# Attention probability buffers widened from three to four slots, with the score, softmax and transpose loops on PE, DVE and ACT re-skewed to run one unit further ahead

A Trainium2 kernel in raw Bass, reviewed for correctness before it was run.

## The reference

~~~python
import math
import jax, jax.numpy as jnp
from jax import lax
import numpy as np
D_MODEL = 1024
BATCH = 1
SEQ = 512
DEPTH = 1
DEC_BATCH = 1
DEC_SEQ = 512
PAST_LEN = 128
HEAD_DIM = 64
N_HEADS = 8
N_KV_HEADS = 2
GROUP = N_HEADS // N_KV_HEADS
WINDOW = 128
BLOCK = 128
NUM_BUCKETS = 32
MAX_DISTANCE = 128
F_GROUPS = 4
F_CH = 128
ATTN_W = N_HEADS * HEAD_DIM
FOUR_W = F_GROUPS * F_CH
MIX_W = ATTN_W + FOUR_W
Q_COLS = ATTN_W
KV_COLS = N_KV_HEADS * HEAD_DIM
IN_COLS = Q_COLS + 2 * KV_COLS + FOUR_W
D_FF = 2816
CONV_W = 3
EPS = 1e-5
ALPHA = (2.0 * DEPTH) ** 0.25
BETA = (8.0 * DEPTH) ** -0.25
kernel_name = "hybrid_swa_fnet_convffn_encoder"
def layer_norm(x, g, b):
    xf = x.astype(jnp.float32)
    mu = jnp.mean(xf, axis=-1, keepdims=True)
    var = jnp.mean(jnp.square(xf - mu), axis=-1, keepdims=True)
    y = (xf - mu) * lax.rsqrt(var + EPS) * g.astype(jnp.float32) + b.astype(jnp.float32)
    return y.astype(x.dtype)
def rms_norm(x, g):
    xf = x.astype(jnp.float32)
    y = xf * lax.rsqrt(jnp.mean(jnp.square(xf), axis=-1, keepdims=True) + EPS) * g.astype(jnp.float32)
    return y.astype(x.dtype)
def t5_bucket(rel):
    nb = NUM_BUCKETS // 2
    ret = jnp.where(rel > 0, nb, 0)
    n = jnp.abs(rel)
    max_exact = nb // 2
    nf = jnp.maximum(n, 1).astype(jnp.float32)
    large = max_exact + (jnp.log(nf / max_exact) / math.log(MAX_DISTANCE / max_exact)
                         * (nb - max_exact)).astype(jnp.int32)
    large = jnp.minimum(large, nb - 1)
    return ret + jnp.where(n < max_exact, n, large)
def windowed_gqa(q, k, v, rel_table, sink):
    B, S, H, hd = q.shape
    nblk = S // BLOCK
    nkeys = 3 * BLOCK
    pad = ((0, 0), (BLOCK, BLOCK), (0, 0), (0, 0))
    kp = jnp.pad(k, pad)
    vp = jnp.pad(v, pad)
    qb = q.reshape(B, nblk, BLOCK, N_KV_HEADS, GROUP, hd).transpose(1, 0, 2, 3, 4, 5)
    band_rel = (jnp.arange(nkeys, dtype=jnp.int32)[None, :] - BLOCK) - jnp.arange(BLOCK, dtype=jnp.int32)[:, None]
    in_window = jnp.abs(band_rel) <= WINDOW
    bias = rel_table[t5_bucket(band_rel)].astype(jnp.float32)
    bias = bias.transpose(2, 0, 1).reshape(N_KV_HEADS, GROUP, BLOCK, nkeys)
    sink_f = sink.astype(jnp.float32).reshape(N_KV_HEADS, GROUP, 1)
    scale = HEAD_DIM ** -0.5
    def one_block(args):
        q_blk, i = args
        start = i * BLOCK
        k_blk = lax.dynamic_slice_in_dim(kp, start, nkeys, axis=1)
        v_blk = lax.dynamic_slice_in_dim(vp, start, nkeys, axis=1)
        kpos = start - BLOCK + jnp.arange(nkeys, dtype=jnp.int32)
        valid = in_window & ((kpos >= 0) & (kpos < S))[None, :]
        logits = jnp.einsum('bqkgd,bjkd->bkgqj', q_blk, k_blk,
                            preferred_element_type=jnp.float32) * scale + bias
        logits = jnp.where(valid, logits, -jnp.inf)
        m = jnp.maximum(jnp.max(logits, axis=-1), sink_f)
        p = jnp.exp(logits - m[..., None])
        denom = jnp.sum(p, axis=-1) + jnp.exp(sink_f - m)
        probs = p / denom[..., None]
        out = jnp.einsum('bkgqj,bjkd->bqkgd', probs, v_blk.astype(jnp.float32))
        return out.astype(q.dtype)
    out = lax.map(one_block, (qb, jnp.arange(nblk, dtype=jnp.int32)))
    return out.transpose(1, 0, 2, 3, 4, 5).reshape(B, S, H * hd)
def fourier_mix(u, w_f):
    B, S, _ = u.shape
    ug = u.reshape(B, S, F_GROUPS, F_CH).astype(jnp.float32)
    z = jnp.fft.fftn(ug, axes=(1, 3), norm="ortho").real
    y = jnp.einsum('bsgc,gcd->bsgd', z, w_f.astype(jnp.float32))
    return y.reshape(B, S, FOUR_W).astype(u.dtype)
def conv_ffn(x, w_up, conv_w, conv_b, w_down):
    h = x @ w_up
    C = h.shape[-1]
    h = lax.conv_general_dilated(h, conv_w.reshape(CONV_W, 1, C).astype(h.dtype),
                                 window_strides=(1,), padding='SAME',
                                 dimension_numbers=('NWC', 'WIO', 'NWC'),
                                 feature_group_count=C) + conv_b
    a, u = jnp.split(h, 2, axis=-1)
    return (jax.nn.gelu(a, approximate=False) * u) @ w_down
def encoder_layer(x, rel_table, w_in, sink, w_f, g_attn, g_four, w_o,
                  ln1_g, ln1_b, w_up, conv_w, conv_b, w_down, ln2_g, ln2_b):
    B, S, _ = x.shape
    h = x @ w_in
    q, k, v, f = jnp.split(h, [Q_COLS, Q_COLS + KV_COLS, Q_COLS + 2 * KV_COLS], axis=-1)
    q = q.reshape(B, S, N_HEADS, HEAD_DIM)
    k = k.reshape(B, S, N_KV_HEADS, HEAD_DIM)
    v = v.reshape(B, S, N_KV_HEADS, HEAD_DIM)
    attn = windowed_gqa(q, k, v, rel_table, sink)
    four = fourier_mix(f, w_f)
    mix = jnp.concatenate([rms_norm(attn, g_attn), rms_norm(four, g_four)], axis=-1) @ w_o
    x = layer_norm(ALPHA * x + mix, ln1_g, ln1_b)
    x = layer_norm(ALPHA * x + conv_ffn(x, w_up, conv_w, conv_b, w_down), ln2_g, ln2_b)
    return x
def encode(x, ln_in_g, ln_in_b, rel_table, w_in, attn_sink, w_fourier, g_attn, g_fourier,
           w_o, ln1_g, ln1_b, w_up, conv_w, conv_b, w_down, ln2_g, ln2_b):
    x = layer_norm(x, ln_in_g, ln_in_b)
    for l in range(DEPTH):
        x = encoder_layer(x, rel_table, w_in[l], attn_sink[l], w_fourier[l], g_attn[l], g_fourier[l],
                          w_o[l], ln1_g[l], ln1_b[l], w_up[l], conv_w[l], conv_b[l], w_down[l],
                          ln2_g[l], ln2_b[l])
    return x
def setup_inputs(seed: int = 0) -> dict:
    key = jax.random.key(seed)
    ks = jax.random.split(key, 24)
    f32 = jnp.float32
    nrm = lambda k, shape, s: jax.random.normal(k, shape, f32) * s
    w_qk = nrm(ks[2], (DEPTH, D_MODEL, Q_COLS + KV_COLS), D_MODEL ** -0.5)
    w_v = nrm(ks[3], (DEPTH, D_MODEL, KV_COLS), BETA * D_MODEL ** -0.5)
    w_fin = nrm(ks[4], (DEPTH, D_MODEL, FOUR_W), D_MODEL ** -0.5)
    return {
        "x_prompt": nrm(ks[0], (BATCH, SEQ, D_MODEL), 1.0),
        "x_sample": nrm(ks[1], (DEC_BATCH, DEC_SEQ, D_MODEL), 1.0),
        "ln_in_g": 1.0 + nrm(ks[5], (D_MODEL,), 0.05),
        "ln_in_b": nrm(ks[6], (D_MODEL,), 0.02),
        "rel_table": nrm(ks[7], (NUM_BUCKETS, N_HEADS), 0.5),
        "w_in": jnp.concatenate([w_qk, w_v, w_fin], axis=-1),
        "attn_sink": nrm(ks[8], (DEPTH, N_HEADS), 0.5),
        "w_fourier": nrm(ks[9], (DEPTH, F_GROUPS, F_CH, F_CH), BETA * F_CH ** -0.5),
        "g_attn": 1.0 + nrm(ks[10], (DEPTH, ATTN_W), 0.05),
        "g_fourier": 1.0 + nrm(ks[11], (DEPTH, FOUR_W), 0.05),
        "w_o": nrm(ks[12], (DEPTH, MIX_W, D_MODEL), BETA * MIX_W ** -0.5),
        "ln1_g": 1.0 + nrm(ks[13], (DEPTH, D_MODEL), 0.05),
        "ln1_b": nrm(ks[14], (DEPTH, D_MODEL), 0.02),
        "w_up": nrm(ks[15], (DEPTH, D_MODEL, 2 * D_FF), D_MODEL ** -0.5),
        "conv_w": nrm(ks[16], (DEPTH, CONV_W, 2 * D_FF), CONV_W ** -0.5),
        "conv_b": nrm(ks[17], (DEPTH, 2 * D_FF), 0.02),
        "w_down": nrm(ks[18], (DEPTH, D_FF, D_MODEL), BETA * D_FF ** -0.5),
        "ln2_g": 1.0 + nrm(ks[19], (DEPTH, D_MODEL), 0.05),
        "ln2_b": nrm(ks[20], (DEPTH, D_MODEL), 0.02),
    }
def reference(x_prompt, x_sample, ln_in_g, ln_in_b, rel_table, w_in, attn_sink, w_fourier,
              g_attn, g_fourier, w_o, ln1_g, ln1_b, w_up, conv_w, conv_b, w_down, ln2_g, ln2_b):
    y_prompt = encode(x_prompt, ln_in_g, ln_in_b, rel_table, w_in, attn_sink, w_fourier, g_attn,
                      g_fourier, w_o, ln1_g, ln1_b, w_up, conv_w, conv_b, w_down, ln2_g, ln2_b)
    y_sample = encode(x_sample, ln_in_g, ln_in_b, rel_table, w_in, attn_sink, w_fourier, g_attn,
                      g_fourier, w_o, ln1_g, ln1_b, w_up, conv_w, conv_b, w_down, ln2_g, ln2_b)
    return (y_prompt, y_sample)
_drawn_inputs = setup_inputs
def setup_inputs(seed=0):
    import zlib
    import numpy as np
    out = dict(_drawn_inputs(seed))
    spreads = {}
    factors = {'attn_sink': 27.461,
     'g_attn': 3.241,
     'g_fourier': 3.343,
     'ln1_b': 2.73,
     'conv_b': 6.542,
     'ln2_b': 2.95}
    for name, (base, spread) in spreads.items():
        noise = np.random.default_rng([zlib.crc32(name.encode()), seed]).standard_normal(out[name].shape)
        drawn = base * np.exp(spread * noise) if base else spread * noise
        out[name] = __import__('jax').numpy.asarray(drawn.astype(out[name].dtype))
    for name, factor in factors.items():
        out[name] = (out[name] * factor).astype(out[name].dtype)
    return out
~~~

## The kernel before

This version passed the check below.

Parts that the change does not touch are left out, as marked.

~~~python
import math
from contextlib import ExitStack
import numpy as np
import concourse.bass as bass
from concourse import mybir
F32 = mybir.dt.float32
F32R = mybir.dt.float32r
ALU = mybir.AluOpType
ACT = mybir.ActivationFunctionType
P = 128
D = 1024
SEQ = 512
NSEQ = 2
KT = D // P
TT = NSEQ * SEQ // P
TB = SEQ // P
HD = 64
HEADS = 8
KV = 2
GRP = HEADS // KV
ATTN_W = HEADS * HD
FG = 4
BUCKETS = 32
WINDOW = 128
D_FF = 2816
FT = D_FF // P
EPS = 1e-5
ALPHA = 2.0 ** 0.25
QK_SCALE = HD ** -0.5
NEG = -1e30
RELS = 512
ORDER = (0, 2, 1, 3)
UNITS = NSEQ * TB * KV
TILES = 6
KTILE, VTILE = 0, 1
FCOL = ATTN_W + 256
# ... lines 37 to 45 left out
PAIRS = ((0, 0), (1, 0), (0, 1), (1, 1), (2, 0), (2, 1), (3, 0), (3, 1))
def unit(n):
    return (*PAIRS[n // 2], n % 2)
STAT_BLOCKS, NORM_BLOCKS = (2, 4, 5, 6), (3, 5, 6, 7)
WO_UNITS = (3, 4, 10, 12)
def key_blocks(blk):
    return [kb for kb in (blk - 1, blk, blk + 1) if 0 <= kb < TB]
def pt_before(n):
    return sum(len(key_blocks(unit(v)[0])) for v in range(n))
def thirds_before(n):
    return sum(1 for v in range(n) if len(key_blocks(unit(v)[0])) == 3)
def qk_count(j):
    b, i = divmod(j, TILES)
    return b * 6 + (2 if i == KTILE else i + 1)
X_BANKS = (6, 7, 4, 5)
# ... lines 61 to 63 left out
BLOCK = {1: 3, 2: 4, 3: 2, 4: 6, 5: 5, 6: 0, 7: 1}
BANK = {1: 0, 6: 0, 7: 0, 4: 0, 5: 1, 3: 1, 2: 2}
UP_BANKS = ((4, 1, 5), (0, 3, 2))
PLAIN = 2
PLAIN_BANKS = ((4, 5, 1, 6), (0, 2, 3, 7))
PAIRED = 18
QUADS = PAIRED // 2
CHUNK = 3
STEPS = 7 * (QUADS // CHUNK)
SLOTS = 5
LAST = FT - PAIRED
DOWN_BANKS = ((6, 7, 4, 5), (1, 0, 2, 3))
X11, X12, X22, S1, S2, S3, S4 = range(7)
B11, B21, B22, T1, T2, T3, T4 = range(7)
TSUM = {T1: 0, T2: 1, T3: 2, T4: 3}
PRODUCTS = ((X11, B11, True, True), (X12, B21, False, True), (S2, T2, False, False), (S1, T1, False, True),
            (S3, T3, True, False), (S4, B22, False, False), (X22, T4, True, False))
TARGETS = ((0, 0, 1), (0, 0, 1), (0, 1, -1), (4, 1, 1), (4, 1, -1), (0, 1, 1), (4, 0, 1))
# ... lines 82 to 90 left out
GROUPS = [(t, h) for h in range(2) for t in range(TB)] + [(t, h) for t in range(TB, TT) for h in range(2)]
# ... lines 92 to 98 left out
def build(nc, x_prompt, x_sample, ln_in_g, ln_in_b, rel_table, w_in, attn_sink, w_fourier, g_attn,
# ... lines 100 to 102 left out
    KB = 1024
# ... lines 104 to 108 left out
    R = 43 * KB + 768
    small = {"at": 40 * KB}
    def keep(name, shape):
        t = at(name, shape, F32, small["at"])
        small["at"] += (4 * int(np.prod(shape[1:])) + 31) // 32 * 32
        assert small["at"] <= R
        return t
    ident = keep("ident", [P, P])
    vec = keep("vec", [P, 40])
    taps = keep("taps", [P, 2, 88])
    bn = keep("bn", [P, 2, 2, 6])
    mv = keep("mv", [P, TT, 2])
    ve = keep("ve", [P, TT])
    rstd = keep("rstd", [P, TT])
    nmr = keep("nmr", [P, TT])
    arstd = keep("arstd", [P, TT])
    anmr = keep("anmr", [P, TT])
    half_neg = keep("half_neg", [P, TT])
    one_neg = keep("one_neg", [P, GRP])
    ones = keep("ones", [P, 1])
    sink8 = keep("sink8", [P, HEADS])
    nsink8 = keep("nsink8", [P, HEADS])
    negm = keep("negm", [P, 3, GRP])
    rowsum = keep("rowsum", [P, 3, GRP])
    rden = keep("rden", [P, 3, GRP])
    vf = keep("vf", [P, TT])
    rf = keep("rf", [P, TT])
    va = keep("va", [P, TT])
    ra = keep("ra", [P, TT])
    xh0 = at("xh0", [P, KT, SEQ], F32R, 71424)
    xl0 = at("xl0", [P, KT, SEQ], F32R, 154368)
    xh1 = at("xh1", [P, KT, SEQ], F32R, 137984)
    xl1 = at("xl1", [P, KT, SEQ], F32R, 55040)
    wir = at("wir", [P, 4, SEQ], F32, 8192)
    wil = at("wil", [P, 4, SEQ], F32R, 8192)
    wih = at("wih", [P, 4, SEQ], F32R, 187136)
    war = at("war", [P, KT, SEQ], F32, 87808)
    wal = at("wal", [P, KT, SEQ], F32R, 87808)
    wah = at("wah", [P, KT, SEQ], F32R, 44800)
    yA = at("yA", [P, 2, SEQ], F32, 124672)
    tr_raw = at("tr_raw", [P, 768], F32, 131840)
    ch_raw = at("ch_raw", [P, 2, P], F32, 38944)
    wf_raw = at("wf_raw", [P, FG, P], F32, 176896)
    ch_hi = at("ch_hi", [P, 2, P], F32R, 35872)
    ch_lo = at("ch_lo", [P, 2, P], F32R, 170752)
# ... lines 154 to 173 left out
    Xh1 = at("Xh1", [P, 4, FG, P], F32R, 8192)
    Fh = at("Fh", [P, 512], F32R, 171776)
    Fl = at("Fl", [P, 512], F32R, 175872)
    odd_rows = [at("odd_rows0", [P, 256], F32, 19456), at("odd_rows1", [P, 256], F32, 20544)]
    mixed = [at("mixed0", [P, 514], F32, 193248), at("mixed1", [P, 514], F32, 169696)]
    sqw = at("sqw", [P, SEQ], F32, 102144)
    sqF = at("sqF", [P, NSEQ, SEQ], F32, 179968)
    sqN = at("sqN", [P, NSEQ, SEQ], F32, 124672)
    st_hi = at("st_hi", [P, 2, KT, P], F32R, 108288)
    st_raw = at("st_raw", [P, 2, KT, P], F32, 116480)
    st_lo = at("st_lo", [P, 2, KT, P], F32R, 116480)
    q00 = at("q00", [P, GRP, SEQ], F32R, 0)
    q01 = at("q01", [P, GRP, SEQ], F32R, 203520)
    kh0 = at("kh0", [P, KV, SEQ], F32R, 104192)
    kl0 = at("kl0", [P, KV, SEQ], F32R, 87808)
    vz0 = at("vz0", [P, TB, P], F32, 128768)
    q10 = at("q10", [P, GRP, SEQ], F32R, 187136)
    q11 = at("q11", [P, GRP, SEQ], F32R, 163584)
    kh1 = at("kh1", [P, KV, SEQ], F32R, 199424)
    kl1 = at("kl1", [P, KV, SEQ], F32R, 195328)
    vz1 = at("vz1", [P, TB, P], F32, 134912)
    vst = at("vst", [P, SEQ], F32, 91904)
    bias8 = at("bias8", [P, HEADS, 3 * P], F32, 26688)
    prob = at("prob", [P, 3, GRP, 3 * P + 1], F32, 8192)
    pT = [at("pT0", [P, 2, 3, GRP * P], F32, 171776), at("pT1", [P, 2, 3, GRP * P], F32, 91904)]
    sqa = at("sqa", [P, GRP * P], F32, 69376)
    sqA = at("sqA", [P, NSEQ, SEQ], F32, 124672)
    resid = at("resid", [P, TB, D], F32, 87808)
    woh0F = at("woh0F", [P, 4, 512], F32R, 52992)
    wor0F = at("wor0F", [P, 4, 512], F32, 61184)
    wol0F = at("wol0F", [P, 4, 512], F32R, 61184)
    woh0A = at("woh0A", [P, 4, 512], F32R, 204544)
    wor0A = at("wor0A", [P, 4, 512], F32, 163584)
    wol0A = at("wol0A", [P, 4, 512], F32R, 163584)
    woh1F = at("woh1F", [P, 4, 512], F32R, 171776)
    wor1F = at("wor1F", [P, 4, 512], F32, 188160)
    wol1F = at("wol1F", [P, 4, 512], F32R, 188160)
    woh1A = at("woh1A", [P, 4, 512], F32R, 179968)
    wor1A = at("wor1A", [P, 4, 512], F32, 196352)
    wol1A = at("wol1A", [P, 4, 512], F32R, 196352)
    mfh0 = at("mfh0", [P, FG, SEQ], F32R, 71424)
    mfl0 = at("mfl0", [P, FG, SEQ], F32R, 79616)
    mah0 = at("mah0", [P, GRP, SEQ], F32R, 116480)
    mal0 = at("mal0", [P, GRP, SEQ], F32R, 108288)
    mfh1 = at("mfh1", [P, FG, SEQ], F32R, 155392)
# ... lines 219 to 221 left out
    U = [at(f"U{s}", [P, 3, SEQ], F32, R + (0, 158)[s] * KB) for s in range(2)]
# ... lines 223 to 241 left out
    SLOT_KB = ((22, 28, 34, 40), (46, 60, 92, 52), (68, 74, 80, 86), (130, 136, 142, 148), (0, 6, 12, 154))
    ga_raw, ga_lo, ga_hi, db_raw, db_lo, db_hi = [[at(f"{n}{i}", [P, CHUNK, 512], dt, R + o[k] * KB) for i, o in enumerate(SLOT_KB)] for n, dt, k in (
        ("ga_raw", F32, 0), ("ga_lo", F32R, 0), ("ga_hi", F32R, 1), ("db_raw", F32, 2), ("db_lo", F32R, 2), ("db_hi", F32R, 3))]
    LAST_KB = ((46, 60, 92, 52), (68, 72, 76, 80), (84, 88, 130, 134), (138, 142, 146, 150))
    g_raw, g_lo, g_hi, d_raw, d_lo, d_hi = [[at(f"{n}{i}", [P, D], dt, R + o[k] * KB) for i, o in enumerate(LAST_KB)] for n, dt, k in (
        ("g_raw", F32, 0), ("g_lo", F32R, 0), ("g_hi", F32R, 1), ("d_raw", F32, 2), ("d_lo", F32R, 2), ("d_hi", F32R, 3))]
    x1_dram = nc.dram_tensor("x1_scratch", [TT, P, D], F32)
    g_dram = nc.dram_tensor("g_scratch", [LAST, P, NSEQ * SEQ], F32)
    gs_dram = nc.dram_tensor("gs_scratch", [7, P, QUADS, 512], F32)
    ts_dram = nc.dram_tensor("ts_scratch", [4, P, QUADS, 512], F32)
    rel_dram = nc.dram_tensor("rel_scratch", [HEADS, P, RELS], F32)
    xh, xl = [xh0, xh1], [xl0, xl1]
    u, Xl, Xh = [u0, u1], [Xl0, Xl1], [Xh0, Xh1]
    XSLOT = (3, 0, 4, 2)
    qs, kh, kl, vz = [[q00, q01], [q10, q11]], [kh0, kh1], [kl0, kl1], [vz0, vz1]
    mfh, mfl, mah, mal = [mfh0, mfh1], [mfl0, mfl1], [mah0, mah1], [mal0, mal1]
    woh, wol, wor = [woh0F, woh0A, woh1F, woh1A], [wol0F, wol0A, wol1F, wol1A], [wor0F, wor0A, wor1F, wor1A]
    with ExitStack() as ctx:
        ps = ctx.enter_context(nc.psum_tensor("ps", [P, 8, 512], F32))
        def sem(name):
            return ctx.enter_context(nc.semaphore(name))
# ... lines 263 to 286 left out
        bf_done, X_hi_done, X_lo_done, s1_ps, f_hi, f_lo, s2_ps, odd_out, four_out, mf_lo, sq_done, sqf_done, ss_ps, var_mix, rstd_mix = [sem(n) for n in (
            "bf_done", "X_hi_done", "X_lo_done", "s1_ps", "f_hi", "f_lo", "s2_ps", "odd_out", "four_out", "mf_lo", "sq_done", "sqf_done", "ss_ps",
            "var_mix", "rstd_mix")]
        s_ps, logit_done, sink_set, ex_done, p_ready, pt_ps, pt_out, pt_third, pv_done, o_sq, o_lo, sqa_done = [
            sem(n) for n in ("s_ps", "logit_done", "sink_set", "ex_done", "p_ready", "pt_ps", "pt_out", "pt_third", "pv_done", "o_sq",
                             "o_lo", "sqa_done")]
        wo_hi, wo_lo, wf_ps, wa_ps, w_free, gb_ready, xn_ready, x0_ready, x1T_ps, y1_done, x1_lo = [sem(n) for n in (
# ... lines 294 to 323 left out
        def _(sp):
# ... lines 325 to 396 left out
            for j in range(4 * (QUADS // CHUNK)):
                start_weight_sum(j)
            sp.wait_ge(logit_done, GRP * UNITS)
            load_wo(1)
            load_wo(2)
            sp.dma_start(gain_bc[:], ln_in_g.partition_broadcast(P)).then_inc(gb_in, 16)
            sp.dma_start(bias_bc[:], ln_in_b.partition_broadcast(P)).then_inc(gb_in, 16)
            load_wo(3)
            sp.wait_ge(pv_done, UNITS // 2)
            for t in range(TT):
                dst = resid[:, t, :] if t < TB else acc[:, t, :]
# ... lines 408 to 504 left out
        def _(pool):
# ... lines 506 to 540 left out
                pool.tensor_tensor(s[:, 0], s[:, 0], s[:, 1], ALU.subtract).then_inc(bf_done, 1)
            def four_squares(b, g):
                pool.wait_ge(sq_done, b * FG + g + 1)
                if g > 1:
                    pool.wait_ge(sqf_done, b * 3 + g - 1)
                if g < FG - 1:
                    pool.tensor_tensor(sqF[:, b, :], sqF[:, b, :], sqw[:], ALU.add).then_inc(sqf_done, 1)
                else:
                    pool.tensor_tensor(sqN[:, b, :], sqF[:, b, :], sqw[:], ALU.add).then_inc(sqf_done, 1)
            for t in range(TB):
                first_norm(t)
            for t in range(TB, TT):
                ln_rstd(t, 0)
            butterfly(0)
            butterfly(1)
            for g in range(1, FG):
                four_squares(0, g)
            four_squares(1, 1)
            def set_sink(n):
                kv = unit(n)[2]
                pool.tensor_scalar(prob[:, n % 3, :, 0:1], nsink8[:, kv * GRP:(kv + 1) * GRP].unsqueeze(2), 1.0, 1.0,
                                   ALU.mult, ALU.mult).then_inc(sink_set, 1)
            pool.wait_ge(sink_ready, 1)
            pool.wait_ge(s1_ps, NSEQ * FG)
            for n in range(3):
                set_sink(n)
            for g in range(2, FG):
                four_squares(1, g)
            def normalise(n):
                blk, b, kv = unit(n)
                s = n % 3
                width = len(key_blocks(blk)) * P
                pool.wait_ge(ex_done, GRP * (n + 1))
                chain.mark(pool.tensor_tensor(rden[:, s, :], rowsum[:, s, :], one_neg[:], ALU.pow))
                chain.settle()
                for j in range(GRP):
                    pool.tensor_scalar(prob[:, s, j, 1:1 + width], prob[:, s, j, 1:1 + width], rden[:, s, j:j + 1], 1.0,
                                       ALU.mult, ALU.mult).then_inc(p_ready, 1)
                if n + 3 < UNITS:
                    set_sink(n + 3)
            def attn_squares(e):
                blk, b = PAIRS[e]
                pool.wait_ge(o_sq, e + 1)
                chain.mark(pool.tensor_tensor(sqa[:, 0:256], sqa[:, 0:256], sqa[:, 256:512], ALU.add))
                chain.settle()
                pool.tensor_tensor(sqA[:, b, blk * P:(blk + 1) * P], sqa[:, 0:P], sqa[:, P:256], ALU.add).then_inc(sqa_done, 1)
            for s in range(-2, UNITS + 4):
                if s + 2 < UNITS:
                    normalise(s + 2)
                if s >= 5 and s % 2:
                    attn_squares((s - 5) // 2)
                if s == 0:
                    pool.wait_ge(var_mix, 1)
                    pool.tensor_tensor(rf[:], vf[:], half_neg[:], ALU.pow).then_inc(rstd_mix, 1)
            pool.wait_ge(var_mix, 2)
            pool.tensor_tensor(ra[:], va[:], half_neg[:], ALU.pow).then_inc(rstd_mix, 1)
            def residual(dst):
                chain.mark(pool.tensor_tensor(dst, dst, gain_bc[:], ALU.mult))
                chain.settle()
                pool.tensor_tensor(dst, dst, bias_bc[:], ALU.add).then_inc(x0_ready, 1)
# ... lines 601 to 640 left out
        def _(pe):
# ... lines 642 to 645 left out
            pe.wait_ge(first_in, 16 * 3)
            pe.transpose(ps[:, 4, 0:16], rows_a[:], ident[0:16, 0:16]).then_inc(setup_ps, 1)
            def keep_clock(n):
                for _ in range(n):
                    pe.transpose(ps[:, 3, 0:P], ident[:], ident[:])
            def turn_first():
                for t, ks, idle in ((0, range(4), 10), (1, range(4), 8), (2, range(1), 6), (3, range(1), 2), (2, range(1, 4), 0), (3, range(1, 4), 0)):
# ... lines 653 to 657 left out
                    for k in ks:
                        if t == 0 and k == 2:
                            pe.wait_ge(setup_out, 1)
                        last = pe.transpose(ps[:, X_BANKS[k], t * P:(t + 1) * P], acc[:, t, k * P:(k + 1) * P], ident[:])
                        if t == TB - 1:
                            last.then_inc(xT_ps, 1)
            def turn_x(b, k):
# ... lines 665 to 670 left out
                for t in range(TB):
                    last = pe.transpose(ps[:, x_bank(i), t * P:(t + 1) * P], acc[:, b * TB + t, k * P:(k + 1) * P], ident[:])
                last.then_inc(xT_ps, 1)
            def four_in(b, k):
# ... lines 675 to 693 left out
            def four_first():
# ... lines 695 to 704 left out
                last.then_inc(f_mm, 1)
            def project(j, h):
                b, i = divmod(j, TILES)
                bank = 4 + j % 2
# ... lines 709 to 722 left out
            def turn_values(b):
# ... lines 724 to 727 left out
                for kb in range(TB):
                    last = pe.transpose(ps[:, bank, kb * P:(kb + 1) * P], vst[:, kb * P:(kb + 1) * P], ident[:])
                last.then_inc(v_ps, 1)
            def turn_rows():
                pe.wait_ge(setup_in, 16 * 15)
                pe.wait_ge(u_out, TB)
                pe.transpose(ps[:, 1, 0:24], rows_b[:], ident[0:24, 0:24])
                for r in range(2):
                    last = pe.transpose(ps[:, 1, 64 + r * 88:152 + r * 88], tap_rows[:, r, :], ident[0:88, 0:88])
                last.then_inc(setup_ps, 1)
            def channel_products():
# ... lines 739 to 754 left out
            for j in range(4):
                for h in range(2):
                    project(j, h)
                    turn_x(1, 2 * j + h)
                    if (j, h) == (2, 0):
# ... lines 760 to 765 left out
            for j in range(4, 6):
                for h in range(2):
                    project(j, h)
            for k in range(KT):
                four_in(1, k)
# ... lines 771 to 797 left out
            def four_square_sums():
# ... lines 799 to 804 left out
                last.then_inc(ss_ps, 1)
            def scores(n, j):
                blk, b, kv = unit(n)
                kbs = key_blocks(blk)
                s = GRP * n + j
                keys = slice(kbs[0] * P, (kbs[-1] + 1) * P)
# ... lines 811 to 818 left out
                if s >= 3:
                    pe.wait_ge(logit_done, s - 2)
                elif s == 2:
                    pe.wait_ge(four_out, 3 * 7)
                out, rows = ps[:, s % 3, 0:len(kbs) * P], qs[b][kv][:, j, blk * P:(blk + 1) * P]
                pe.matmul(out, rows, kh[b][:, kv, keys], start=True, stop=False)
                pe.matmul(out, rows, kl[b][:, kv, keys], start=False, stop=True).then_inc(s_ps, 1)
            def turned(n, i):
                if i < 2:
                    pe.wait_ge(pt_out, 2 * n + i + 1)
                else:
                    pe.wait_ge(pt_third, thirds_before(n + 1))
            def turn_probs(n, i):
                if i == 0:
                    pe.wait_ge(p_ready, 4 * n + 4)
                    if n == 0:
                        pe.wait_ge(qk_lo, qk_count(10))
                        pe.wait_ge(four_out, 3 * 8)
                if i < 2 and n:
                    turned(n - 1, i)
                elif i == 2 and thirds_before(n):
                    pe.wait_ge(pt_third, thirds_before(n))
                if n == 2 and i == 2:
                    pe.wait_ge(qk_lo, 12)
                for j in range(GRP):
                    last = pe.transpose(ps[:, 3 + i, j * P:(j + 1) * P], prob[:, n % 3, j, 1 + i * P:1 + (i + 1) * P], ident[:])
                last.then_inc(pt_ps, 1)
            def weigh_pair(e, blocks):
                blk, b = PAIRS[e]
                kbs = key_blocks(blk)
                if e == 0:
                    pe.wait_ge(vz_out, 2)
                    pe.wait_ge(var_mix, 1)
                elif e == 1:
                    pe.wait_ge(mf_lo, 8)
                    pe.wait_ge(sq_done, 8)
                elif blocks[0] == 0:
                    pe.wait_ge(o_sq, e - 1)
                    pe.wait_ge(o_lo, e - 1)
                for i in blocks:
                    turned(2 * e + 1, i)
                    for kv in range(KV):
                        n, rows = 2 * e + kv, slice(kv * HD, (kv + 1) * HD)
                        last = pe.matmul(ps[rows, 6 + e % 2, :], vz[b][:, kbs[i], rows], pT[n % 4 // 2][:, n % 2, i, :],
                                         start=i == 0, stop=i == len(kbs) - 1)
                if blocks[-1] == len(kbs) - 1:
                    last.then_inc(pv_done, 1)
            def out_four(g):
                t, h = GROUPS[g]
                b, tok = t // TB, slice(t % TB * P, (t % TB + 1) * P)
                if g == 0:
                    pe.wait_ge(pt_third, thirds_before(12))
                elif g == 1:
                    pe.wait_ge(logit_done, 63)
                elif g == 2:
                    pe.wait_ge(logit_done, 64)
                else:
                    pe.wait_ge(w_free, max(g - 2, 2))
# ... lines 877 to 881 left out
            def out_attn(g):
                t, h = GROUPS[g]
                b, tok = t // TB, slice(t % TB * P, (t % TB + 1) * P)
                if g < 3:
                    pe.wait_ge(pt_out, 2 * UNITS)
                    pe.wait_ge(logit_done, 64)
                    pe.wait_ge(o_lo, PAIRS.index((t % TB, b)) + 1)
                elif g == 3:
# ... lines 890 to 903 left out
            to_freq(0)
            project(6, 0)
            to_freq(1)
            to_channels(0)
            project(6, 1)
            to_freq(2)
            to_channels(1)
            project(7, 0)
            to_freq(3)
            to_channels(2)
            project(7, 1)
            to_freq(4)
            to_channels(3)
            project(8, 0)
            turn_values(1)
            to_freq(5)
            to_channels(4)
            project(8, 1)
            to_freq(6)
            to_channels(5)
            to_freq(7)
            project(9, 0)
            to_channels(6)
            project(9, 1)
            to_channels(7)
            for j in range(3):
                scores(0, j)
            project(10, 0)
            scores(0, 3)
            scores(1, 0)
            scores(1, 1)
            project(10, 1)
            scores(1, 2)
            scores(1, 3)
            project(11, 0)
            four_square_sums()
            project(11, 1)
            for n in range(UNITS):
                if n >= UNITS - 2:
                    out_four(n - UNITS + 2)
                for j in range(GRP):
                    if n + 2 < UNITS:
                        scores(n + 2, j)
                    if 1 <= j <= len(key_blocks(unit(n)[0])):
                        turn_probs(n, j - 1)
                if n >= 2:
                    blocks = range(len(key_blocks(PAIRS[n // 2 - 1][0])))
                    weigh_pair(n // 2 - 1, blocks[-1:] if n % 2 else blocks[:-1])
            weigh_pair(UNITS // 2 - 1, range(2))
            out_four(2)
            out_attn(0)
            attn_square_sums()
            out_attn(1)
            out_attn(2)
            def turn_x1(b, k):
                i = b * KT + (SEQ1.index(k) if b else k)
                if i == 0:
                    pe.wait_ge(var_mix, 2)
                if i % KT == 0:
                    pe.wait_ge(norm_dve, 3 + TB + TB * (b + 1))
                if i >= 2:
                    pe.wait_ge(y1_done, i - 1)
                for t in range(TB):
                    last = pe.transpose(ps[:, 6 + i % 2, t * P:(t + 1) * P], acc[:, b * TB + t, k * P:(k + 1) * P], ident[:])
                last.then_inc(x1T_ps, 1)
            for g in range(3, 16):
                out_four(g)
                for k in X1_BLOCKS.get(g, ()):
                    turn_x1(0, k)
                out_attn(g)
# ... lines 974 to 1093 left out
        def _(dve):
# ... lines 1095 to 1179 left out
            dve.wait_ge(setup_in, 16 * 15)
            dve.tensor_scalar(nsink8[:], sink8[:], -1.0, None, ALU.mult).then_inc(sink_ready, 1)
            by_head = tab[:].unsqueeze(2).to_broadcast([BUCKETS + 1, HEADS, P // HEADS])
            chain.mark(dve.tensor_scalar(tabr_hi[:].rearrange("k (h r) -> k h r", h=HEADS), by_head, 1.0, None, ALU.mult))
            chain.mark(dve.tensor_scalar(hot_r[:], hot[:], 1.0, None, ALU.mult))
# ... lines 1185 to 1263 left out
            st_low(9)
            freq_low(5)
            four_low(3)
            four_mix(4)
            proj_low(8)
            freq_low(6)
            four_low(4)
            four_mix(5)
            st_low(10)
            zero_keys(1, (1,))
            freq_low(7)
            four_low(5)
            four_mix(6)
            proj_low(9)
            def logits(n, j):
                blk, b, kv = unit(n)
                kbs = key_blocks(blk)
                width = len(kbs) * P
                first = (kbs[0] - blk + 1) * P
                h = kv * GRP + j
                if n >= 3 and j == 0:
                    dve.wait_ge(pt_ps, pt_before(n - 2))
                dve.wait_ge(s_ps, GRP * n + j + 1)
                dve.tensor_tensor_reduce(prob[:, n % 3, j, 1:1 + width], ps[:, (GRP * n + j) % 3, 0:width],
                                         bias8[:, h, first:first + width], -1.0, nsink8[:, h:h + 1],
                                         ALU.add, ALU.min, negm[:, n % 3, j:j + 1]).then_inc(logit_done, 1)
            def probs_out(n, i):
                dve.wait_ge(pt_ps, pt_before(n) + i + 1)
                if n >= 4:
                    dve.wait_ge(pv_done, (n - 4) // 2 + 1)
                dve.tensor_scalar(pT[n % 4 // 2][:, n % 2, i, :], ps[:, 3 + i, :], 1.0, None, ALU.mult).then_inc(pt_out, 1)
            def attn_low(e):
                blk, b = PAIRS[e]
                dve.wait_ge(o_sq, e + 1)
                cols = slice(blk * P, (blk + 1) * P)
                lo_part(mal[b][:, :, cols], ps[:, 6 + e % 2, :].rearrange("p (j q) -> p j q", j=GRP), mah[b][:, :, cols], o_lo)
            def wo_low(p, k):
                dve.wait_ge(wo_hi, 4 * p + k + 1)
                gain = V_GMIX + (4 if p % 2 == 0 else 0) + k
                dve.scalar_tensor_tensor(out=wol[p][:, k, :], in0=wor[p][:, k, :], scalar=vec[:, gain:gain + 1], in1=f32(woh[p][:, k, :]),
                                         op0=ALU.mult, op1=ALU.subtract).then_inc(wo_lo, 1)
            dve.wait_ge(bias_in, 16 * HEADS)
            dve.wait_ge(sink_ready, 1)
            for j in range(GRP):
                logits(0, j)
                if j == 2:
                    four_mix(7)
            logits(1, 0)
            logits(1, 1)
            four_low(6)
            st_low(11)
            four_low(7)
            proj_low(10)
            logits(1, 2)
            logits(1, 3)
            dve.wait_ge(ss_ps, 1)
            dve.tensor_scalar(vf[:], ps[:, 6, 0:TT], 1.0 / (FG * P), EPS, ALU.mult, ALU.add).then_inc(var_mix, 1)
            for n in range(UNITS):
                for j in range(GRP):
                    if n + 2 < UNITS and j < 2:
                        logits(n + 2, j)
                    if n + 2 < UNITS and j == 1:
                        logits(n + 2, 2)
                        logits(n + 2, 3)
                    if 1 <= j <= 2:
                        probs_out(n, j - 1)
                if n == 0:
                    proj_low(11)
                if n >= 5 and n % 2:
                    attn_low((n - 5) // 2)
                if n - 1 in WO_UNITS:
                    wo_low(0, WO_UNITS.index(n - 1))
                if n == UNITS - 1:
                    for k in range(4):
                        wo_low(1, k)
                    attn_low(UNITS // 2 - 2)
            attn_low(UNITS // 2 - 1)
            for k in range(4):
                wo_low(2, k)
            dve.wait_ge(ss_ps, 2)
            dve.tensor_scalar(va[:], ps[:, 7, 0:TT], 1.0 / ATTN_W, EPS, ALU.mult, ALU.add).then_inc(var_mix, 1)
            def out_add(g):
                t, h = GROUPS[g]
                cols = slice(512 * h, 512 * h + 512)
                dve.wait_ge(wf_ps, g + 1)
                if g == 0:
                    dve.wait_ge(rstd_mix, 1)
                    dve.wait_ge(rstd_mix, 2)
                    dve.wait_ge(gb_ready, 1)
# ... lines 1353 to 1637 left out
        def _(act):
            def copy(out, in_, done=None, scale=1.0):
                ins = act.activation(out, in_, ACT.Copy, scale=scale) if scale != 1.0 else act.activation(out, in_, ACT.Copy)
                if done is not None:
                    ins.then_inc(done, 1)
                return ins
            act.dma_start(ident[:], identity).then_inc(first_in, 16)
            act.dma_start(rows_a[0:8, :], ln_in_g.rearrange("(k p) -> k p", p=P)).then_inc(first_in, 16)
            act.dma_start(rows_a[8:16, :], ln_in_b.rearrange("(k p) -> k p", p=P)).then_inc(first_in, 16)
            def norm_x(t, cols):
                act.wait_ge(nmr_ready, t + 1)
                act.activation(acc[:, t, cols], acc[:, t, cols], ACT.Identity, bias=nmr[:, t:t + 1], scale=rstd[:, t:t + 1]).then_inc(norm_act, 1)
            def wi_high(m):
                act.wait_ge(wi_in[m % KT], 16 * (m // KT + 1))
# ... lines 1652 to 1662 left out
            def x_pass(b, k):
                i = b * KT + k
                act.wait_ge(xT_ps, i + 1)
                gain, bias = vec[:, V_LNIN_G + k:V_LNIN_G + k + 1], vec[:, V_LNIN_B + k:V_LNIN_B + k + 1]
                act.activation(xh[b][:, k, :], ps[:, x_bank(i), :], ACT.Identity, bias=bias, scale=gain).then_inc(x_hi, 1)
                if i >= 2:
                    act.wait_ge(x_lo, i - 1)
                act.activation(yA[:, k % 2, :], ps[:, x_bank(i), :], ACT.Identity, bias=bias, scale=gain).then_inc(y_done, 1)
            def proj_high(j):
                b, i = divmod(j, TILES)
                act.wait_ge(proj_ps, j + 1)
# ... lines 1674 to 1706 left out
            x_pass(1, 0)
            proj_high(0)
            x_pass(1, 1)
            x_pass(1, 2)
            st_high(2)
            proj_high(1)
            x_pass(1, 3)
            x_pass(1, 4)
# ... lines 1715 to 1718 left out
            values_out(0)
            proj_high(2)
            x_pass(1, 5)
            x_pass(1, 6)
# ... lines 1723 to 1727 left out
            copy(ab_hi[:].rearrange("p g c d -> p c g d"), ps[:, 2:4, :].rearrange("p c (g d) -> p c g d", g=FG), setup_out)
            proj_high(3)
            x_pass(1, 7)
            st_high(5)
# ... lines 1732 to 1734 left out
            act.dma_start(rel_dram[:].rearrange("h (r c) x -> (h r) c x", c=HEADS),
                          rel8[:].unsqueeze(1).to_broadcast([P, HEADS, RELS])).then_inc(rel_out, 16)
            proj_high(4)
            for m in range(8, 12):
                wi_high(m)
            copy(tr_hi[:], tr_raw[:], set_hi)
            proj_high(5)
            def x_parts_high(b):
                for i, ready in ((2, 1), (3, 3), (0, 5), (1, 6)):
# ... lines 1744 to 1773 left out
            odd_high(0)
            proj_high(6)
            x_parts_high(1)
            four_high(0)
# ... lines 1778 to 1782 left out
            odd_high(2)
            proj_high(7)
            four_high(2)
            freq_high(4)
# ... lines 1787 to 1789 left out
            values_out(1)
            freq_high(5)
            odd_high(4)
            proj_high(8)
            four_high(4)
            freq_high(6)
            odd_high(5)
            st_high(10)
            four_high(5)
            freq_high(7)
            odd_high(6)
            proj_high(9)
            four_high(6)
            odd_high(7)
            def exp(n, j):
                blk, b, kv = unit(n)
                width = len(key_blocks(blk)) * P
                act.wait_ge(logit_done, GRP * n + j + 1)
                if j == 0:
                    act.wait_ge(sink_set, n + 1)
                act.activation(prob[:, n % 3, j, 0:1 + width], prob[:, n % 3, j, 0:1 + width], ACT.Exp, bias=negm[:, n % 3, j:j + 1], scale=-1.0,
                               accum_out=rowsum[:, n % 3, j:j + 1]).then_inc(ex_done, 1)
            def probs_third(n):
                act.wait_ge(pt_ps, pt_before(n) + 3)
                if n >= 4:
                    act.wait_ge(pv_done, (n - 4) // 2 + 1)
                copy(pT[n % 4 // 2][:, n % 2, 2, :], ps[:, 5, :], pt_third)
            def attn_high(e):
                blk, b = PAIRS[e]
                act.wait_ge(pv_done, e + 1)
                copy(mah[b][:, :, blk * P:(blk + 1) * P], ps[:, 6 + e % 2, :].rearrange("p (j q) -> p j q", j=GRP))
                if e:
                    act.wait_ge(sqa_done, e)
                act.activation(sqa[:], ps[:, 6 + e % 2, :], ACT.Square).then_inc(o_sq, 1)
            def wo_high(p, k):
                if k == 0:
                    act.wait_ge(wo_in[p], 32)
                gain = V_GMIX + (4 if p % 2 == 0 else 0) + k
                act.activation(woh[p][:, k, :], wor[p][:, k, :], ACT.Copy, scale=vec[:, gain:gain + 1]).then_inc(wo_hi, 1)
            for j in range(GRP):
                exp(0, j)
            st_high(11)
            four_high(7)
            exp(1, 0)
            exp(1, 1)
            proj_high(10)
            exp(1, 2)
            exp(1, 3)
            for n in range(UNITS):
                for j in range(GRP):
                    if n + 2 < UNITS:
                        exp(n + 2, j)
                    if j == 2 and len(key_blocks(unit(n)[0])) == 3:
                        probs_third(n)
                if n == 0:
                    proj_high(11)
                if n >= 4 and n % 2 == 0:
                    attn_high(n // 2 - 2)
                if n in WO_UNITS:
                    wo_high(0, WO_UNITS.index(n))
                elif n == UNITS - 1:
                    for k in range(4):
                        wo_high(1, k)
                    attn_high(UNITS // 2 - 2)
            attn_high(UNITS // 2 - 1)
            def residual_norm(t):
                act.wait_ge(x_in[t], 32)
                dst = resid[:, t, :] if t < TB else acc[:, t, :]
                act.activation(dst, dst, ACT.Identity, bias=anmr[:, t:t + 1], scale=arstd[:, t:t + 1]).then_inc(xn_ready, 1)
            for k in range(4):
                wo_high(2, k)
            act.wait_ge(gb_in, 32)
            copy(bias_bc[:], bias_bc[:], gb_ready, ALPHA)
            for k in range(4):
                wo_high(3, k)
            act.wait_ge(anmr_ready, 1)
            for t in range(TT):
                residual_norm(t)
            def x1_pass(b, k):
                i = b * KT + (SEQ1.index(k) if b else k)
                act.wait_ge(x1T_ps, i + 1)
                gain, bias = vec[:, V_LN1_G + k:V_LN1_G + k + 1], vec[:, V_LN1_B + k:V_LN1_B + k + 1]
                high = x1h0[:, k, :] if b == 0 else b12h[:, k, :] if k < 4 else b22h[:, k - 4, :]
                act.activation(high, ps[:, 6 + i % 2, :], ACT.Identity, bias=bias, scale=gain)
                act.activation(y1[b][:, k, :], ps[:, 6 + i % 2, :], ACT.Identity, bias=bias, scale=gain).then_inc(y1_done, 1)
            def plain_high(v, part):
                if part == 0:
# ... lines 1877 to 1911 left out
            def centre(v, src, part, b):
                col = v + part * FT
                act.activation(hc[:, part, b, :], src, ACT.Identity, bias=taps[:, 1, col + 2 * FT:col + 2 * FT + 1],
                               scale=taps[:, 0, col + 2 * FT:col + 2 * FT + 1]).then_inc(hc_ready, 1)
            def gelu(v, b):
                act.wait_ge(conv_done, 4 * v + ((1, 3)[b] if v < PLAIN else (1, 4)[b]))
# ... lines 1918 to 2047 left out
_INS = ["x_prompt", "x_sample", "ln_in_g", "ln_in_b", "rel_table", "w_in", "attn_sink", "w_fourier", "g_attn",
        "g_fourier", "w_o", "ln1_g", "ln1_b", "w_up", "conv_w", "conv_b", "w_down", "ln2_g", "ln2_b"]
def kernel(**inputs):
# ... lines 2051 to 2058 left out
    args = [nc.dram_tensor(name, a.shape, mybir.dt.from_np(a.dtype), kind="ExternalInput").ap() for name, a in arrays.items()]
    outs = [nc.dram_tensor(name, (1, SEQ, D), F32, kind="ExternalOutput").ap() for name in ("out_prompt", "out_sample")]
# ... lines 2061 to 2064 left out
~~~

## The change

The change lets scores, logits and exponentials run three units ahead of the probability transposes instead of two, so that PE waits less on the softmax chain. A fourth probability buffer `prob3` takes the space freed by moving `vz1`, and `negm`, `rowsum` and `rden` grow to four slots. The PE, DVE and ACT loops become `for m in range(UNITS + 1)` with `n = m - 1`: front-end work uses `m + 2` and back-end work uses `n`. The second half of `project(11)` and the first three `out_four` groups are placed as filler work inside the PE loop.

~~~diff
--- before.py
+++ after.py
@@ -127,11 +127,11 @@
     one_neg = keep("one_neg", [P, GRP])
     ones = keep("ones", [P, 1])
     sink8 = keep("sink8", [P, HEADS])
     nsink8 = keep("nsink8", [P, HEADS])
-    negm = keep("negm", [P, 3, GRP])
-    rowsum = keep("rowsum", [P, 3, GRP])
-    rden = keep("rden", [P, 3, GRP])
+    negm = keep("negm", [P, 4, GRP])
+    rowsum = keep("rowsum", [P, 4, GRP])
+    rden = keep("rden", [P, 4, GRP])
     vf = keep("vf", [P, TT])
     rf = keep("rf", [P, TT])
     va = keep("va", [P, TT])
     ra = keep("ra", [P, TT])
@@ -190,12 +190,14 @@
     q10 = at("q10", [P, GRP, SEQ], F32R, 187136)
     q11 = at("q11", [P, GRP, SEQ], F32R, 163584)
     kh1 = at("kh1", [P, KV, SEQ], F32R, 199424)
     kl1 = at("kl1", [P, KV, SEQ], F32R, 195328)
-    vz1 = at("vz1", [P, TB, P], F32, 134912)
+    vz1 = at("vz1", [P, TB, P], F32, 184064)
     vst = at("vst", [P, SEQ], F32, 91904)
     bias8 = at("bias8", [P, HEADS, 3 * P], F32, 26688)
     prob = at("prob", [P, 3, GRP, 3 * P + 1], F32, 8192)
+    prob3 = at("prob3", [P, GRP, 3 * P + 1], F32, 130816)
+    probs = [prob[:, 0], prob[:, 1], prob[:, 2], prob3[:]]
     pT = [at("pT0", [P, 2, 3, GRP * P], F32, 171776), at("pT1", [P, 2, 3, GRP * P], F32, 91904)]
     sqa = at("sqa", [P, GRP * P], F32, 69376)
     sqA = at("sqA", [P, NSEQ, SEQ], F32, 124672)
     resid = at("resid", [P, TB, D], F32, 87808)
@@ -557,28 +559,28 @@
                 four_squares(0, g)
             four_squares(1, 1)
             def set_sink(n):
                 kv = unit(n)[2]
-                pool.tensor_scalar(prob[:, n % 3, :, 0:1], nsink8[:, kv * GRP:(kv + 1) * GRP].unsqueeze(2), 1.0, 1.0,
+                pool.tensor_scalar(probs[n % 4][:, :, 0:1], nsink8[:, kv * GRP:(kv + 1) * GRP].unsqueeze(2), 1.0, 1.0,
                                    ALU.mult, ALU.mult).then_inc(sink_set, 1)
             pool.wait_ge(sink_ready, 1)
             pool.wait_ge(s1_ps, NSEQ * FG)
-            for n in range(3):
+            for n in range(4):
                 set_sink(n)
             for g in range(2, FG):
                 four_squares(1, g)
             def normalise(n):
                 blk, b, kv = unit(n)
-                s = n % 3
+                s = n % 4
                 width = len(key_blocks(blk)) * P
                 pool.wait_ge(ex_done, GRP * (n + 1))
                 chain.mark(pool.tensor_tensor(rden[:, s, :], rowsum[:, s, :], one_neg[:], ALU.pow))
                 chain.settle()
                 for j in range(GRP):
-                    pool.tensor_scalar(prob[:, s, j, 1:1 + width], prob[:, s, j, 1:1 + width], rden[:, s, j:j + 1], 1.0,
+                    pool.tensor_scalar(probs[s][:, j, 1:1 + width], probs[s][:, j, 1:1 + width], rden[:, s, j:j + 1], 1.0,
                                        ALU.mult, ALU.mult).then_inc(p_ready, 1)
-                if n + 3 < UNITS:
-                    set_sink(n + 3)
+                if n + 4 < UNITS:
+                    set_sink(n + 4)
             def attn_squares(e):
                 blk, b = PAIRS[e]
                 pool.wait_ge(o_sq, e + 1)
                 chain.mark(pool.tensor_tensor(sqa[:, 0:256], sqa[:, 0:256], sqa[:, 256:512], ALU.add))
@@ -840,9 +842,9 @@
                     pe.wait_ge(pt_third, thirds_before(n))
                 if n == 2 and i == 2:
                     pe.wait_ge(qk_lo, 12)
                 for j in range(GRP):
-                    last = pe.transpose(ps[:, 3 + i, j * P:(j + 1) * P], prob[:, n % 3, j, 1 + i * P:1 + (i + 1) * P], ident[:])
+                    last = pe.transpose(ps[:, 3 + i, j * P:(j + 1) * P], probs[n % 4][:, j, 1 + i * P:1 + (i + 1) * P], ident[:])
                 last.then_inc(pt_ps, 1)
             def weigh_pair(e, blocks):
                 blk, b = PAIRS[e]
                 kbs = key_blocks(blk)
@@ -936,22 +938,23 @@
             scores(1, 2)
             scores(1, 3)
             project(11, 0)
             four_square_sums()
-            project(11, 1)
-            for n in range(UNITS):
-                if n >= UNITS - 2:
-                    out_four(n - UNITS + 2)
+            for m in range(UNITS + 1):
+                n = m - 1
+                if m >= UNITS - 2:
+                    out_four(m - UNITS + 2)
                 for j in range(GRP):
-                    if n + 2 < UNITS:
-                        scores(n + 2, j)
-                    if 1 <= j <= len(key_blocks(unit(n)[0])):
+                    if m + 2 < UNITS:
+                        scores(m + 2, j)
+                    if m == 0 and j == 2:
+                        project(11, 1)
+                    if m and 1 <= j <= len(key_blocks(unit(n)[0])):
                         turn_probs(n, j - 1)
                 if n >= 2:
                     blocks = range(len(key_blocks(PAIRS[n // 2 - 1][0])))
                     weigh_pair(n // 2 - 1, blocks[-1:] if n % 2 else blocks[:-1])
             weigh_pair(UNITS // 2 - 1, range(2))
-            out_four(2)
             out_attn(0)
             attn_square_sums()
             out_attn(1)
             out_attn(2)
@@ -1280,14 +1283,14 @@
                 kbs = key_blocks(blk)
                 width = len(kbs) * P
                 first = (kbs[0] - blk + 1) * P
                 h = kv * GRP + j
-                if n >= 3 and j == 0:
-                    dve.wait_ge(pt_ps, pt_before(n - 2))
+                if n >= 4 and j == 0:
+                    dve.wait_ge(pt_ps, pt_before(n - 3))
                 dve.wait_ge(s_ps, GRP * n + j + 1)
-                dve.tensor_tensor_reduce(prob[:, n % 3, j, 1:1 + width], ps[:, (GRP * n + j) % 3, 0:width],
+                dve.tensor_tensor_reduce(probs[n % 4][:, j, 1:1 + width], ps[:, (GRP * n + j) % 3, 0:width],
                                          bias8[:, h, first:first + width], -1.0, nsink8[:, h:h + 1],
-                                         ALU.add, ALU.min, negm[:, n % 3, j:j + 1]).then_inc(logit_done, 1)
+                                         ALU.add, ALU.min, negm[:, n % 4, j:j + 1]).then_inc(logit_done, 1)
             def probs_out(n, i):
                 dve.wait_ge(pt_ps, pt_before(n) + i + 1)
                 if n >= 4:
                     dve.wait_ge(pv_done, (n - 4) // 2 + 1)
@@ -1317,19 +1320,18 @@
             logits(1, 2)
             logits(1, 3)
             dve.wait_ge(ss_ps, 1)
             dve.tensor_scalar(vf[:], ps[:, 6, 0:TT], 1.0 / (FG * P), EPS, ALU.mult, ALU.add).then_inc(var_mix, 1)
-            for n in range(UNITS):
-                for j in range(GRP):
-                    if n + 2 < UNITS and j < 2:
-                        logits(n + 2, j)
-                    if n + 2 < UNITS and j == 1:
-                        logits(n + 2, 2)
-                        logits(n + 2, 3)
-                    if 1 <= j <= 2:
-                        probs_out(n, j - 1)
-                if n == 0:
+            for m in range(UNITS + 1):
+                n = m - 1
+                if m + 2 < UNITS:
+                    for j in range(GRP):
+                        logits(m + 2, j)
+                if m == 0:
                     proj_low(11)
+                    continue
+                for i in range(2):
+                    probs_out(n, i)
                 if n >= 5 and n % 2:
                     attn_low((n - 5) // 2)
                 if n - 1 in WO_UNITS:
                     wo_low(0, WO_UNITS.index(n - 1))
@@ -1806,10 +1808,10 @@
                 width = len(key_blocks(blk)) * P
                 act.wait_ge(logit_done, GRP * n + j + 1)
                 if j == 0:
                     act.wait_ge(sink_set, n + 1)
-                act.activation(prob[:, n % 3, j, 0:1 + width], prob[:, n % 3, j, 0:1 + width], ACT.Exp, bias=negm[:, n % 3, j:j + 1], scale=-1.0,
-                               accum_out=rowsum[:, n % 3, j:j + 1]).then_inc(ex_done, 1)
+                act.activation(probs[n % 4][:, j, 0:1 + width], probs[n % 4][:, j, 0:1 + width], ACT.Exp, bias=negm[:, n % 4, j:j + 1], scale=-1.0,
+                               accum_out=rowsum[:, n % 4, j:j + 1]).then_inc(ex_done, 1)
             def probs_third(n):
                 act.wait_ge(pt_ps, pt_before(n) + 3)
                 if n >= 4:
                     act.wait_ge(pv_done, (n - 4) // 2 + 1)
@@ -1834,16 +1836,17 @@
             exp(1, 1)
             proj_high(10)
             exp(1, 2)
             exp(1, 3)
-            for n in range(UNITS):
+            for m in range(UNITS + 1):
+                n = m - 1
                 for j in range(GRP):
-                    if n + 2 < UNITS:
-                        exp(n + 2, j)
-                    if j == 2 and len(key_blocks(unit(n)[0])) == 3:
+                    if m + 2 < UNITS:
+                        exp(m + 2, j)
+                    if m == 0 and j == 2:
+                        proj_high(11)
+                    if m and j == 2 and len(key_blocks(unit(n)[0])) == 3:
                         probs_third(n)
-                if n == 0:
-                    proj_high(11)
                 if n >= 4 and n % 2 == 0:
                     attn_high(n // 2 - 2)
                 if n in WO_UNITS:
                     wo_high(0, WO_UNITS.index(n))
~~~

## The check

The check is the build for the chip, then a run in the instruction-level simulator with its race detector on. The run must end, and the outputs must be finite and agree with the reference within bounds. The ways it can end:

A. it passes
B. a data race: two accesses to the same memory (SBUF, PSUM or DRAM) that nothing orders, a PSUM bank conflict among them
C. a semaphore race: a wait that different increments can meet, or an increment or clear that is not ordered with a wait and can change what the wait sees
D. deadlock or hang: instructions wait on each other for ever, whether the build finds the cycle, the simulator stops, or the run times out
E. NaN or inf turns up in an output or on the way
F. wrong values: finite, but they differ from the reference by more than the check allows
G. a read of memory that was never written or still holds another tile's data, or an access out of bounds
H. the build refuses the kernel: no space, an operand or instruction that the hardware rules do not allow, or a check of the builder such as low-precision accumulation
I. the chip stops the program with an error

## The review, before the run

**Ring of four.**
- `logits(n)` writes slot `n % 4` after `pt_ps >= pt_before(n - 3)`, so units 0..n-4 are transposed. That is the right distance.
- `set_sink(n + 4)` follows `normalise(n)` on Pool, which has waited `ex_done`, and PE never reads column 0. Safe.
- `negm`, `rowsum` and `rden` are ordered by the same chain: exp, `ex_done`, `p_ready`, `pt_ps`.
- Each of the three grows from 48 to 64 bytes, and `keep` rounds both to 64. Nothing after them moves.

**Addresses.**
- `prob3` covers 130816..136976, from the end of `vz0` across the old `vz1`. `set_sink(3)` waits `s1_ps >= 8`, so anything `to_freq` reads there is finished.
- `vz1` now covers 184064..186112, directly after `pT0` and `sqF`. `woh1A` (179968..188160) overlaps it, but `wo_high(3, k)` comes after `attn_high(7)`, which waits `pv_done >= 8`. Safe.
- Some allocations are not shown. An earlier occupant of 184064, or a later one of 130816, cannot be excluded. This leaves some chance of a race.

**Start of the loop.**
- At m=0, PE runs `scores(2, 0..2)`, `project(11, 1)`, `scores(2, 3)`. DVE's `logits(2, 3)` needs `project(11, 1)` to finish. From the visible order, its weights and bank 5 were released by earlier DVE work.
- `proj_low(11)` follows, and `n == 2 and i == 2` still waits `qk_lo >= 12`.
- `unit(-1)` is never used, because `m and` short-circuits.

**Steady state.**
- PE at m issues `scores(m+2)` interleaved with `turn_probs(m-1)`. DVE at m runs `logits(m+2)`, then `probs_out(m-1)`.
- `turn_probs(n)` needs `probs_out(n-1)`, done by DVE one trip earlier.
- `weigh_pair(e)` starts at n=2e+2 and needs `attn_low(e-2)` at n=2e+1. No cycle.
- `probs_third`, `attn_high` and `attn_squares` keep their distances in n.

**End of the loop: the least trustworthy place.** `out_four` is keyed to `m`, while the work that feeds it is keyed to `n`.
- Before, `out_four(0)` ran at the top of n=14, after `turn_probs(13)`. Now `if m >= UNITS - 2: out_four(m - UNITS + 2)` runs it at the top of m=14, where n=13. That puts it before `turn_probs(13, 0)` and `turn_probs(13, 1)`.
- `out_four(0)` is group (t=0, h=0), so it uses weight block p=0 (`woh0F`, `wol0F`) over all four k.
- `WO_UNITS = (3, 4, 10, 12)`, and DVE tests `if n - 1 in WO_UNITS`. The low parts for k=0..3 are therefore made at n=4, 5, 11 and 13.
- The last one, `wo_low(0, 3)`, is issued on DVE at m=14, after `probs_out(13, 0)`, `probs_out(13, 1)` and `attn_low(4)`.
- `probs_out(13, 0)` waits `pt_ps >= pt_before(13) + 1`. Only `turn_probs(13, 0)` gives that increment, and PE reaches it only after `out_four(0)`.

The body of `out_four` is not fully shown, but it must read `wol[0][:, 3, :]`. The visible `pt_third >= thirds_before(12)` wait orders PE with ACT and says nothing about `wo_low(0, 3)`. Since the old version passed the race detector, a wait for `wo_lo >= 4` must be in the left-out lines.

The cycle is then closed:
- PE in `out_four(0)` waits for the fourth `wo_lo`.
- DVE holds that increment behind `probs_out(13, 0)`.
- `probs_out(13, 0)` waits for PE's `turn_probs(13, 0)`.

Both queues execute these in program order. The Trainium skill's TensorE page says matmuls are not reordered and VectorE is strict FIFO. At this point `wo_lo` stands at 3 and `pt_ps` at `pt_before(13)`. ACT and Pool cannot help: `wo_high(0, 3)` was issued at n=12 and is not what is missing.

`out_four(1)` and `out_four(2)` add no new cycle: their `logit_done` waits of 63 and 64 are met by logits issued at m=13. The repair is to key `out_four` to `n`, or to make `wo_low(0, 3)` one unit earlier.

**Numerics.** The arithmetic is unchanged.

Chances: A 6, B 10, C 1, D 75, E 1, F 3, G 2, H 1, I 1.

Forecast: D.

## The result

The version deadlocked.

~~~text
DeadlockException: Deadlock detected!
simulate(): machine quiescent with 30 timeline(s) still parked — deadlock:
  core 0 I-2451: parked on DeviceAcquire { device: Engine { engine: PE, component: WAIT_STAGE }, role: OTHER, parts: DeviceParts { mask: 65535, mode: 0 } }
  core 0 I-2451: parked on SemWait { wait: SyncWait { sync_type: semaphore, id: 210, ant_name: Some("wo_lo"), wait_mode: sem_ge_imm, wait_value: Some(4), wait_reg: None }, receive_overhead_ns: 29 }
  core 0 I-2452: parked on DeviceAcquire { device: Engine { engine: PE, component: WAIT_STAGE }, role: OTHER, parts: DeviceParts { mask: 65535, mode: 0 } }
  core 0 I-2453: parked on DeviceAcquire { device: Engine { engine: PE, component: WAIT_STAGE }, role: OTHER, parts: DeviceParts { mask: 65535, mode: 0 } }
  core 0 I-2455: parked on DeviceAcquire { device: Engine { engine: PE, component: WAIT_STAGE }, role: OTHER, parts: DeviceParts { mask: 65535, mode: 0 } }
  core 0 I-359: parked on SemWait { wait: SyncWait { sync_type: semaphore, id: 205, ant_name: Some("pv_done"), wait_mode: sem_ge_imm, wait_value: Some(8), wait_reg: None }, receive_overhead_ns: 0 }
  core 0 I-7013: parked on SemWait { wait: SyncWait { sync_type: semaphore, id: 202, ant_name: Some("pt_ps"), wait_mode: sem_ge_imm, wait_value: Some(35), wait_reg: None }, receive_overhead_ns: 11 }
  core 0 I-864: parked on SemWait { wait: SyncWait { sync_type: semaphore, id: 206, ant_name: Some("o_sq"), wait_mode: sem_ge_imm, wait_value: Some(6), wait_reg: None }, receive_overhead_ns: 35 }
  core 0 I-866: parked on DeviceAcquire { device: Engine { engine: Pool, component: WAIT_STAGE }, role: OTHER, parts: DeviceParts { mask: 65535, mode: 0 } }
  core 0 I-868: parked on DeviceAcquire { device: Engine { engine: Pool, component: WAIT_STAGE }, role: OTHER, parts: DeviceParts { mask: 65535, mode: 0 } }
  core 0 I-870: parked on DeviceAcquire { device: Engine { engine: Pool, component: WAIT_STAGE }, role: OTHER, parts: DeviceParts { mask: 65535, mode: 0 } }
  core 0 I-872: parked on DeviceAcquire { device: Engine { engine: Pool, component: WAIT_STAGE }, role: OTHER, parts: DeviceParts { mask: 65535, mode: 0 } }
  core 0 I-874: parked on DeviceAcquire { device: Engine { engine: Pool, component: WAIT_STAGE }, role: OTHER, parts: DeviceParts { mask: 65535, mode: 0 } }
  core 0 I-876: parked on DeviceAcquire { device: Engine { engine: Pool, component: WAIT_STAGE }, role: OTHER, parts: DeviceParts { mask: 65535, mode: 0 } }
[cut]
~~~

## The repair

A later version passed the same check. Against the failing version:

~~~diff
--- before.py
+++ after.py
@@ -1327,20 +1327,20 @@
                     for j in range(GRP):
                         logits(m + 2, j)
                 if m == 0:
                     proj_low(11)
                     continue
                 for i in range(2):
                     probs_out(n, i)
                 if n >= 5 and n % 2:
                     attn_low((n - 5) // 2)
-                if n - 1 in WO_UNITS:
-                    wo_low(0, WO_UNITS.index(n - 1))
+                if m - 1 in WO_UNITS:
+                    wo_low(0, WO_UNITS.index(m - 1))
                 if n == UNITS - 1:
                     for k in range(4):
                         wo_low(1, k)
                     attn_low(UNITS // 2 - 2)
             attn_low(UNITS // 2 - 1)
             for k in range(4):
                 wo_low(2, k)
             dve.wait_ge(ss_ps, 2)
             dve.tensor_scalar(va[:], ps[:, 7, 0:TT], 1.0 / ATTN_W, EPS, ALU.mult, ALU.add).then_inc(var_mix, 1)
@@ -1842,20 +1842,20 @@
                 for j in range(GRP):
                     if m + 2 < UNITS:
                         exp(m + 2, j)
                     if m == 0 and j == 2:
                         proj_high(11)
                     if m and j == 2 and len(key_blocks(unit(n)[0])) == 3:
                         probs_third(n)
                 if n >= 4 and n % 2 == 0:
                     attn_high(n // 2 - 2)
-                if n in WO_UNITS:
-                    wo_high(0, WO_UNITS.index(n))
+                if m in WO_UNITS:
+                    wo_high(0, WO_UNITS.index(m))
                 elif n == UNITS - 1:
                     for k in range(4):
                         wo_high(1, k)
                     attn_high(UNITS // 2 - 2)
             attn_high(UNITS // 2 - 1)
             def residual_norm(t):
                 act.wait_ge(x_in[t], 32)
                 dst = resid[:, t, :] if t < TB else acc[:, t, :]
                 act.activation(dst, dst, ACT.Identity, bias=anmr[:, t:t + 1], scale=arstd[:, t:t + 1]).then_inc(xn_ready, 1)
~~~

## Which parts matter

Each of these was run through the same check:

- only the part of the repair at lines 1336 to 1337 (from `if n - 1 in WO_UNITS:`) of the failing version: passed the check
- only the part of the repair at lines 1851 to 1852 (from `if n in WO_UNITS:`) of the failing version: deadlocked, as before

## Why

**The fault.** The re-skew separates a producer from its consumer. PE now runs the first four-output group by the leading index: `if m >= UNITS - 2: out_four(m - UNITS + 2)`. DVE still makes that group's weights by the trailing index: `if n - 1 in WO_UNITS: wo_low(0, WO_UNITS.index(n - 1))`, with `n = m - 1`.

`WO_UNITS` is (3, 4, 10, 12). DVE therefore makes the four low parts of weight block 0 at n = 4, 5, 11 and 13, which is m = 5, 6, 12 and 14.

**Code order on PE, trip m = 14 (n = 13).** `out_four(0)` comes first. `turn_probs(13, 0)` and `turn_probs(13, 1)` follow inside the j loop.

**Code order on DVE, trip m = 14.** No logits are left, since m + 2 = 16. Next come `probs_out(13, 0)`, `probs_out(13, 1)` and `attn_low(4)`, and only then `wo_low(0, 3)`.

**The cycle.**
- `out_four(0)` needs the fourth `wo_lo`. Three have been given by then.
- The fourth comes from `wo_low(0, 3)`, which stands behind `probs_out(13, 0)` on DVE.
- `probs_out(13, 0)` waits for `pt_before(13) + 1`. Units 0 to 12 have 2, 2, 3, 3, 2, 2, 3, 3, 3, 3, 3, 3 and 2 key blocks, which sum to 34, so the wait is for 35.
- The 35th `pt_ps` comes from `turn_probs(13, 0)`, which stands behind `out_four(0)` on PE.

**The tool's text.** It shows PE at `wo_lo` with `wait_value: Some(4)` and a waiter on `pt_ps` with `wait_value: Some(35)`. Among the printed lines only `probs_out(13, 0)` asks for 35. The largest values in `logits` and `probs_third` are 32.

The wait on `o_sq` for 6 fits Pool's `attn_squares(5)`. That needs `attn_high(5)`, which needs `weigh_pair(5)` to finish later in PE's blocked trip. It is a victim of the cycle.

In the version before, `out_four(0)` ran at the top of n = 14. By then PE had already issued `turn_probs(13)`, so DVE could reach `wo_low(0, 3)`.

**The repair.** The DVE part, `if m - 1 in WO_UNITS:`, moves `wo_low(0, 3)` to m = 13. There it stands behind `probs_out(12, 0)` and `probs_out(12, 1)`, whose transposes PE issues in trip m = 13, before `out_four(0)`. Its own wait on `wo_hi` is met by ACT's `wo_high(0, 3)` at n = 12, also trip m = 13, which needs nothing from PE's trip 14. This cuts the cycle itself. The wait stays in place, so it is a cure and no check is silenced. Run alone, this part passed.

The ACT part, `if m in WO_UNITS:`, moves the high parts one trip earlier. Alone it deadlocked as before, because it leaves `wo_low(0, 3)` behind `probs_out(13, 0)`. It is not needed to end the deadlock.

The four-slot ring, `prob3` and the moved `vz1` are untouched by the repair, and the version that keeps them passes.

**Not settled.** The tool text does not name the engine of the `pt_ps` waiter. It does not name the queue behind the `pv_done` wait for 8 either; SP's printed `sp.wait_ge(pv_done, UNITS // 2)` asks for that value, and ACT cannot pass `attn_high(5)` to reach `attn_high(7)`. What the ACT part gains, if anything, is not shown by these runs.

## On a chip

It would hang on a chip too, since the cycle lies in the program order of two engines and in real semaphore waits. The Trainium skill's TensorE page says that MATMULs stay in program order and that VectorE is strict FIFO, so pulling LDWEIGHTS ahead on PE cannot deliver the missing `pt_ps` increment. That it would end as a runtime timeout is inferred from the skill and was not run.

## The review in hindsight

The forecast was right, and so was the cause. The deciding step was the remark that "`out_four` is keyed to `m`, while the work that feeds it is keyed to `n`", followed by laying out PE's and DVE's trip m = 14 in code order. The `wo_lo >= 4` wait was inferred from the old version having passed the race detector, and the tool text confirms it. The review left `pt_before(13) + 1` as a formula; evaluating it gives the 35 in the message.

Of its two proposed repairs, making `wo_low(0, 3)` one unit earlier matches the DVE part that passed alone.

The other, "key `out_four` to `n`", is incomplete as stated (not run). With n ending at 15, the loop would call only groups 0 and 1. The change had already deleted the separate `out_four(2)` after the loop, so group 2 would never be issued. Counting the calls over the trips would have shown that.

## What to carry to other kernels

When a loop is re-skewed into a leading and a trailing index, list every filler task in it and check, engine by engine, which index each producer and its consumer now use. For each consumer that moves earlier, find the producer's place in its own in-order queue and read every wait that stands in front of it. If one of those waits needs something the consumer's engine issues later, the loop deadlocks, even though each direct dependency looks right on its own.
